# A change to a kernel

A Trainium2 kernel in raw Bass. Each change is traced through the code before it is run; then its result is given, and at the end why.

## The inputs

From the reference program:

~~~python
D_MODEL = 1024
BATCH = 1
SEQ = 256
DEPTH = 2
GRID_W = 64
CTX_LEN = 256
N_MIXERS = 2
GLA_HEADS = 4
GLA_DK = D_MODEL // 2
GLA_DV = D_MODEL
GLA_DK_HEAD = GLA_DK // GLA_HEADS
GLA_DV_HEAD = GLA_DV // GLA_HEADS
GLA_LOW_RANK = 16
GLA_GATE_NORM = 16.0
GLA_CHUNK = 64
ROPE_BASE = 10000.0
NA_HEADS = 16
NA_HEAD_DIM = D_MODEL // NA_HEADS
NA_KH = 8
NA_KW = 16
D_FF = 2816
CONV_W = 3
EPS = 1e-6
DEPTH_2 = 1
N_META = 16
D_MIX = D_MODEL
D_HYENA = D_MIX // 2
D_HGRN = D_MIX - D_HYENA
HYENA_ORDER = 2
SHORT_CONV = 3
FILTER_EMB = 33
FILTER_BANDS = (FILTER_EMB - 1) // 2
FILTER_HIDDEN = 64
DECAY_TARGET = 1e-2
FAST_DECAY_PCT = 0.3
SLOW_DECAY_PCT = 1.5
HGRN_HEAD_DIM = 128
HGRN_HEADS = D_HGRN // HGRN_HEAD_DIM
CHUNK = 64
N_GROUPS = 8
EXPERTS_PER_GROUP = 8
N_EXPERTS = N_GROUPS * EXPERTS_PER_GROUP
TOP_K = 2
D_EXPERT = D_MODEL // 2
MOE_BLOCK = 128
D_HYENA_PROJ = (HYENA_ORDER + 1) * D_HYENA
D_HGRN_PROJ = 5 * D_HGRN
D_IN_PROJ = D_HYENA_PROJ + D_HGRN_PROJ
def setup_inputs(seed=0):
    out = dict(first_inputs(seed))
    for name, value in second_inputs(seed + 1).items():
        if name != "x":
            out[name + "_2"] = value
    return out
def setup_inputs(seed=0):
    import zlib
    import numpy as np
    out = dict(_drawn_inputs(seed))
    spreads = {}
    factors = {'norm1_g': 3.395,
     'norm2_g': 3.411,
     'ffn_conv_b': 3.646,
     'gla_a_b': 3.18,
     'gla_norm_g': 5.121,
     'na_rpb': 7.567,
     'conv_b_2': 2.674,
     'filt_freq_2': 6.135,
     'hyena_norm_2': 5.34,
     'lb_fwd_2': 8.0,
     'lb_bwd_2': 8.0,
     'hgrn_norm_2': 6.954,
     'norm_mix_2': 3.166,
     'norm_ffn_2': 4.088,
     'norm_final_2': 5.642}
    for name, (base, spread) in spreads.items():
        noise = np.random.default_rng([zlib.crc32(name.encode()), seed]).standard_normal(out[name].shape)
        drawn = base * np.exp(spread * noise) if base else spread * noise
        out[name] = __import__('jax').numpy.asarray(drawn.astype(out[name].dtype))
    for name, factor in factors.items():
        out[name] = (out[name] * factor).astype(out[name].dtype)
    return out
~~~

## The kernel

This version passes the check below. Parts that the changes do not touch are left out, as marked.

~~~python
from contextlib import ExitStack
import numpy as np
import concourse.bass as bass
from concourse import mybir
F32 = mybir.dt.float32
F32R = mybir.dt.float32r
I32 = mybir.dt.int32
U32 = mybir.dt.uint32
ALU = mybir.AluOpType
ACT = mybir.ActivationFunctionType
AX_X = mybir.AxisListType.X
P = 128
D = 1024
DC = D // P
NT = 256
TT = 512
D_FF = 2816
FC = D_FF // P
HEADS = 4
# ... lines 20 to 22 left out
N_META = 16
T2 = N_META + NT
NFFT = 2 * T2
NF = T2 + 1
HY = 512
HC = HY // P
EMB, HID = 33, 64
# ... lines 30 to 44 left out
GATE_NORM = 16.0
FT = [(0, 128), (128, 128), (256, NF - 256)]
TTILE = [(0, 128), (128, 128), (256, T2 - 256)]
# ... lines 48 to 94 left out
def build(nc, d, out):
    ctx = ExitStack()
    with ctx:
# ... lines 98 to 107 left out
        S = Sems()
        pb = [ctx.enter_context(nc.psum_tensor(f"bank{i}", [P, 512], F32)) for i in range(8)]
# ... lines 110 to 113 left out
        sq = sb("sq", [P, 2, TT])
        rstd = sb("rstd", [P, TT])
# ... lines 116 to 139 left out
        def col(name, i, n=1, rows=P):
            o = COL[name][0] + i
            return cols[0:rows, o:o + n]
        ident = ka[:, 0:128]
# ... lines 144 to 195 left out
        xflat = xT[:, :, :].rearrange("p a b -> p (a b)")
        zT = hflat[:, 0:DC * T2].rearrange("p (a b) -> p a b", b=T2)
        h2T = xflat[:, 0:DC * T2].rearrange("p (a b) -> p a b", b=T2)
        w_dft = hflat[:, DC * T2:DC * T2 + 3 * 2 * NF].rearrange("p (a b) -> p a b", b=2 * NF)
        w_inv = xflat[:, DC * T2:DC * T2 + 6 * T2].rearrange("p (a b) -> p a b", b=T2)
        t = carve()
        y_cat, hy_u = t(DC, T2), t(12, T2)
        b2_at = t.at[0]
        q_q, q_k, q_lf, q_g, q_v = t(HEADS, T2), t(2 * HEADS, T2), t(2 * HEADS, T2), t(2, HY), t(3, HY)
# ... lines 205 to 210 left out
        t0 = carve(0)
        t.at[0] = q_at + DC * T2
        q_set = [(t0(2, T2), t0(2, T2), t0(2, NT), t0(2, NT), t(2, NT), t(2, NT))]
        assert t0.at[0] <= DC * T2
        f_a, f_h, f_z, f_w12, f_k = t(T2), t(T2), t(T2), t(2, HID), t(T2)
# ... lines 216 to 223 stand in the diff
        r_lg, r_t1, r_t2 = t(2, NG + NE), t(2, NE), t(2, NE)
        r_sm, r_oh, r_M = t(20, 2), t(6, 16), t(3, 2, NE)
        r_cnt, r_key, r_gate, r_kg, r_kx = t(7, NE), t(2, 2), t(2, 2), t(2, 2), t(2, 2)
        r_off, r_tab, r_cur, r_T = t(EXTRA), t(EXTRA + 1), t(1), t(4, P)
        assert t.at[0] <= DC * T2
# ... lines 229 to 271 left out
        f_hs, f_hd = [ring[r][:, 0:6 * HY].rearrange("p (o a b) -> p o a b", o=2, b=HY) for r in out2_ring]
# ... lines 273 to 280 left out
        class G:
            T, DV, m0, nc_, tail, scale, base = TT, 256, 0, 8, None, 1.0 / GATE_NORM, 0
# ... lines 283 to 289 left out
            v = staticmethod(lambda tt, p0, n, h, e: g_v[p0:p0 + n, tt, 256 * h + 128 * e:256 * h + 128 * e + 128])
            vv = staticmethod(lambda tt, p0, n, h: g_v[p0:p0 + n, tt, 256 * h:256 * h + 256])
            o = staticmethod(lambda h, e: g_qk[:, 4 * e + h, :])
            y = staticmethod(lambda h, e: g_qk[:, 4 * e + h, :])
            gain = staticmethod(lambda h, e: col("gng", e))
            gate = staticmethod(lambda h, e: g_sr[:, e, :])
            norm = staticmethod(lambda h: f"gla{h}")
        H_TILES = [(N_META, 128), (N_META + 128, 128), (0, N_META)]
# ... lines 298 to 303 stand in the diff
        def u_ahead(cf, hd):
            return hd * NU
        norms = {}
        seen = [0, 0]
        def two(h, dr):
            return 2 * (h % 2) + dr
        def norm_plan(name, chunks):
            norms[name] = (seen[0], seen[1])
# ... lines 312 to 314 left out
        for h in range(HEADS):
# ... lines 316 to 318 left out
        norm_plan("hyena", HC)
# ... lines 320 to 358 left out
        def _(pool):
            pool.dma_start(xT[:, :, :], d["xT"].rearrange("(c p) t -> p c t", p=P)).then_inc(S["xT_in"], 16)
            for i, n in enumerate((1024, 256, 128, 512)):
# ... lines 362 to 369 left out
            pool.wait_ge(S["zeroed"], 1)
            for i in range(2 * NA_H):
                if i >= 4:
                    pool.wait_ge(S["na_add"], i - 3)
                pool.dma_start(n_bias[:, i % 4, 0:NT], d["na_bias"][i // 2, i % 2]).then_inc(S[f"na_bias_in{i % 4}"], 16)
            pool.wait_ge(S["ffn_out_mm"], 2 * DC)
            pool.dma_start(zT[:, :, 0:N_META], d["metaT"].rearrange("(c p) t -> p c t", p=P)).then_inc(S["meta_in"], 16)
            pool.dma_start(f_z[0:EMB, :], d["k_zT"]).then_inc(S["filt_in"], 16)
            pool.dma_start(f_w12[0:EMB, 0, :], d["filt_w1_2"]).then_inc(S["filt_in"], 16)
            pool.dma_start(f_w12[0:HID, 1, :], d["filt_w2_2"]).then_inc(S["filt_in"], 16)
            pool.wait_ge(S["ffn_out_x"], 3 * DC)
            pool.dma_start(q_scan, d["k_scan2"][:, 0:2 * T2]).then_inc(S["b2_in"], 16)
            pool.dma_start(q_mask, d["k_scan2"][:, 2 * T2:2 * T2 + 2 * P].rearrange("p (a n) -> p a n", n=P)).then_inc(S["b2_in"], 16)
            pool.wait_ge(S["fin_h"], DC)
            for i, (t0, n) in enumerate(TTILE):
                pool.dma_start(w_dft[0:n, i, :], d["k_dft"][t0:t0 + n, :]).then_inc(S["dft_in"], 16)
# ... lines 386 to 399 stand in the diff
            pool.dma_start(wr, d["w_route"].rearrange("(c p) n -> p c n", p=P)).then_inc(S["route_in"], 16)
            pool.dma_start(gains, d["k_gains"]).then_inc(S["route_in"], 16)
        @block.tensor
        def _(pe):
# ... lines 404 to 407 left out
            def norm_chunk(name, c, chunks, bank, T, n):
                q0, _ = norms[name]
                pe.wait_ge(S["sq_ready"], q0 + c + 1)
                mm(pb[bank][:, 0:T], ON[n], sq[:, (q0 + c) % 2, 0:T], start=c == 0, stop=c == chunks - 1).then_inc(S["sq_used"], 1)
            def norm_sum(name, chunks, bank, T, n):
                for c in range(chunks):
                    norm_chunk(name, c, chunks, bank, T, n)
# ... lines 415 to 481 left out
            def ada_turn(g):
# ... lines 483 to 485 left out
                pe.transpose(ada_bank(g)[:, 0:P], ada_rows_sb[g // ADA_N][:, g % 2, :], ident).then_inc(S["ada_tr"], 1)
# ... lines 487 to 537 left out
            def scan_head(cf, hd):
# ... lines 539 to 545 left out
                if n >= 1:
                    pe.wait_ge(S["kd_cp"], n)
                if hd >= 3 and dr:
                    pe.wait_ge(S["rstd_ready"], norms[cf.norm(h - 1)][1] + 1)
# ... lines 550 to 552 left out
                if h >= 1:
                    pe.wait_ge(S["o_ev"], 2 * h)
# ... lines 555 to 557 left out
            def scan_norm(cf, h, hd):
                pe.wait_ge(S["kd_cp"], hd + 1)
                norm_sum(cf.norm(h), cf.DV // 128, 3, cf.T, cf.DV)
            def scan_updates(cf, hd):
                h, dr = hd // 2, hd % 2
                pe.wait_ge(S["kd_cp"], hd + 1)
                for i, c in enumerate(cf.order[dr][:-1]):
                    _, m, tt, p0 = cf.chunks[c]
# ... lines 566 to 570 left out
            def scan_out(cf, h):
                pe.wait_ge(S["att_cp"], 2 * h + 2)
                pe.wait_ge(S["state"], u_ahead(cf, 2 * h + 2))
                for e in range(cf.DV // 128):
                    if h >= 1 and e == 0:
                        pe.wait_ge(S["o_ev"], 2 * h)
# ... lines 577 to 606 left out
            pe.wait_ge(S["rstd_ready"], norms["n2_0"][1] + 1)
            ffn(0, TT, "n1_1")
            pe.wait_ge(S["rstd_ready"], norms["n1_1"][1] + 1)
# ... lines 610 to 671 left out
            pe.wait_ge(S["rstd_ready"], norms["n2_1"][1] + 1)
            ffn(1, NT, "fin")
            pe.wait_ge(S["ffn_out_x"], 3 * DC)
            pe.wait_ge(S["rstd_ready"], norms["fin"][1] + 1)
            norm_sum("mix", DC, 7, T2, 1024)
            pe.wait_ge(S["rstd_ready"], norms["mix"][1] + 1)
            def in2(slab, units, name, ev, prev, ahead=0):
                for u in range(units):
# ... lines 680 to 685 left out
                        pe.wait_ge(S[prev[0]], prev[1] - 3 + u)
                    for c in range(DC):
                        if slab + u == 0:
                            pe.wait_ge(S["h_lo"], 4 * DC + c + 1)
                        last = split_mm(pb[u % 4][:, 0:T2], wh[:, c, o:o + 128], wl[:, c, o:o + 128], h2_hi[:, c, :], h2_lo[:, c, :],
                                        c == 0, c == DC - 1)
                    last.then_inc(S[name], 1)
            in2(0, 12, "hy_mm", "hy_conv", None)
            pe.wait_ge(S["filt_in"], 48)
            mm(pb[4][0:HID, 0:T2], f_w12[0:EMB, 0, :], f_z[0:EMB, :], start=True, stop=True).then_inc(S["filt_mm"], 1)
            in2(3, 8, "hg_mm", "hg_ev", ("hy_conv", 12))
            in2(5, 4, "hg_mm", "hg_ev", ("hg_ev", 8), 8)
            pe.wait_ge(S["filt_sin"], 1)
            mm(pb[5][0:HID, 0:T2], f_w12[0:HID, 1, :], f_h[0:HID, :], start=True, stop=True).then_inc(S["filt_mm"], 1)
            pe.wait_ge(S["hg_ev"], 12)
            for k in range(12, 16):
                wh, wl = w_half[k % 3], half(place_r[FIRST["in2"] + k // 2], k % 2)
                pe.wait_ge(S["w_lo"], W_IN2 + k + 1)
                for u, (t0, m) in enumerate(H_TILES if k < 14 else H_TILES[:2]):
                    b = (u if k < 14 else 3 * (u + 1))
                    for c in range(DC):
                        last = split_mm(pb[b][0:m, 256 * (k % 2):256 * (k % 2) + 256], h2_hi[:, c, t0:t0 + m], h2_lo[:, c, t0:t0 + m],
                                        wh[:, c, :], wl[:, c, :], c == 0, c == DC - 1)
                    last.then_inc(S["hg_v_mm"], 1)
            def head_scores(h):
                tb, tm, tg, e2, e3, qe3 = q_set[h % 2]
                pe.wait_ge(S["decayed"], A_DECAYED + 5 * (h + 1))
                if h >= 1:
                    pe.wait_ge(S["att_cp"], A_ATT + h)
                late = CH // 2
                for dr in range(2):
                    for tt in range(2):
                        o, t0 = P * (2 * dr + tt), P * tt
                        x = late * (1 - dr)
                        mm(pb[2][:, o:o + P].rearrange("p (c n) -> p c n", n=CH)[:, :, x:x + late], e2[:, dr, t0:t0 + P],
                           tg[:, dr, t0:t0 + P].rearrange("p (c n) -> p c n", n=CH)[:, :, x:x + late], start=True, stop=True)
                        for c in range(2):
                            r0 = CH * c + late * dr
                            last = mm(pb[2][r0:r0 + late, o + r0:o + r0 + late], e2[:, dr, t0 + r0:t0 + r0 + late], tg[:, dr, t0 + r0:t0 + r0 + late],
                                      start=True, stop=True, skip_group_check=True)
                last.then_inc(S["att_mm"], 1)
                if h >= 1:
                    pe.wait_ge(S["kd_cp"], A_KD + h)
                    pe.wait_ge(S["state"], A_STATE + 7 * h)
                for dr in range(2):
                    for tt in range(2):
                        o, t0 = P * (2 * dr + tt), N_META + P * tt
                        pe.transpose(pb[3][:, o:o + P], tm[:, dr, t0:t0 + P], ident)
                pe.transpose(pb[5][0:N_META, 3 * P:4 * P], tm[:, 0, 0:N_META], ident).then_inc(S["kd_tr"], 1)
            def head_updates(h):
                pe.wait_ge(S["kd_cp"], A_KD + h + 1)
                v = q_v[:, :, P * h:P * h + P]
                mm(pb[4][:, 0:P], q_kdt[0:N_META, 4, :], v[0:N_META, 2, :], start=True, stop=True)
                for c, dr in ((0, 0), (1, 0), (2, 0), (3, 1), (2, 1), (1, 1)):
                    p0, (b, i) = CH * (c % 2), H_U[dr][c]
                    u = mm(pb[b][:, P * i:P * i + P], q_kdt[p0:p0 + CH, 2 * dr + c // 2, :], v[p0:p0 + CH, c // 2, :], start=True, stop=True)
                    if dr and c < 3:
                        u.then_inc(S["u_mm"], 1)
            def head_out(h):
# ... lines 745 to 750 left out
                for tt in range(2):
                    o = P * tt
                    for dr in range(2):
                        mm(bank[:, o:o + P], q_att[:, 2 * dr + tt, :], q_v[:, tt, P * h:P * h + P], start=dr == 0, stop=False, skip_group_check=True)
                    terms = [(c, dr, H_FROM[dr][c]) for dr in range(2) for c in (2 * tt, 2 * tt + 1) if c in H_FROM[dr]]
                    for i, (c, dr, st) in enumerate(terms):
                        r0 = CH * (c % 2)
                        last = mm(bank[r0:r0 + CH, o:o + P], qe3[:, dr, CH * c:CH * c + CH], q_S[:, st, :], start=False, stop=i == len(terms) - 1,
                                  skip_group_check=True)
                last.then_inc(S["o_mm"], 1)
            def filter_rows(g):
# ... lines 762 to 769 stand in the diff
                src = f_hs if i < 3 else f_hd
                pe.wait_ge(S["filt_hd"], 6)
                if g >= 2:
                    pe.wait_ge(S["spec_ev"], g - 1)
                for k, (t0, n) in enumerate(TTILE):
                    last = mm(pb[g % 2][0:m, :], w_dft[0:n, k, (i // 3) * NF + f0:(i // 3) * NF + f0 + m], src[0:n, od, k, :], start=k == 0, stop=k == 2)
# ... lines 776 to 784 stand in the diff
            filter_rows(2)
            head_scores(1)
            filter_rows(3)
            head_out(0)
# ... lines 789 to 811 stand in the diff
                for tt in range(2):
                    o = 256 * (h % 2) + P * tt
                    last = pe.transpose(pb[6 + h // 2][:, o:o + P], q_g[:, tt, P * h:P * h + P], ident)
# ... lines 815 to 857 stand in the diff
                for k in range(4):
                    last = mm(pb[b][:, :], y_cat[:, k, t0:t0 + P], w2[hf][:, k, :], start=False, stop=k == 3, skip_group_check=True)
                last.then_inc(S["proj_mm"], 1)
            for b, (i, hf) in enumerate(TH):
                pe.wait_ge(S["h2_set"], i + 6)
                for c in range(4):
                    last = pe.transpose(pb[4 + b][:, P * c:P * c + P], r_h2[:, i, 512 * hf + P * c:512 * hf + P * c + P], ident)
# ... lines 865 to 910 left out
            def combine_mm(buf, k, n):
                i, hf = TH[k]
                return mm(pb[(5, 6, 7, 5)[k]][:, :], r_SgT[0:n, buf, P * i:P * i + P], y_g[0:n, buf, 512 * hf:512 * hf + 512], start=True, stop=True)
            def gather(g, hf):
# ... lines 915 to 917 left out
                gather_mm(g % 2, hf, P).then_inc(S["xw_mm"], 1)
# ... lines 919 to 992 left out
        def _(act):
# ... lines 994 to 999 left out
            def A(out, in_, func, **kw):
                if func in TABLE_OF:
                    tables(TABLE_OF[func])
                return act.activation(out, in_, func, **kw)
# ... lines 1004 to 1011 left out
            def ada_condition(l):
                act.wait_ge(S["sc_zero"], l + 1)
                A(ada_sc[:, :, 0:2], col("c2", 0, 2 * DC).rearrange("p (c n) -> p c n", n=2), ACT.Silu).then_inc(S["sc_ready"], 1)
            def ada_read(g):
# ... lines 1016 to 1018 left out
                A(ada_rows_sb[g // ADA_N][:, g % 2, :], ada_rows_bank(g)[:, 0:P], ACT.Copy).then_inc(S["ada_row"], 1)
            ada_condition(0)
            def copies(n, mmsem, evsem, bank, dst, func=ACT.Copy, scale=None, ahead=0):
                for u in range(n):
# ... lines 1023 to 1025 left out
                    A(o, b, func, **({} if scale is None else {"scale": scale(u)})).then_inc(S[evsem], 1)
            def copy(mmsem, count, evsem, bank, dst, func=ACT.Copy, **kw):
                act.wait_ge(S[mmsem], count)
                A(dst, bank, func, **kw).then_inc(S[evsem], 1)
            def square(q0, c, s, made=None):
                if made:
                    act.wait_ge(S[made[0]], made[1] + made[2] * (c + 1))
                if q0 + c >= 2:
                    act.wait_ge(S["sq_used"], q0 + c - 1)
                A(sq[:, (q0 + c) % 2, 0:s.shape[1]], s, ACT.Square).then_inc(S["sq_ready"], 1)
            def squares(name, chunks, src, made=None):
                q0, _ = norms[name]
                for c in range(chunks):
                    square(q0, c, src(c), made)
            def root_factor(name, chunks, bank, T):
                q0, i = norms[name]
                tables(LOG_EXP)
                act.wait_ge(S["ones_set"], 6)
                act.wait_ge(S["sq_used"], q0 + chunks)
                if i >= 1:
                    act.wait_ge(S["norm_done"], i)
                A(rstd[:, 0:T], pb[bank][:, 0:T], ACT.Ln, bias=eps[:, 0:1]).then_inc(S["rstd_ln"], 1)
                act.wait_ge(S["rstd_ln"], i + 1)
                A(rstd[:, 0:T], rstd[:, 0:T], ACT.Exp, scale=-0.5).then_inc(S["rstd_ready"], 1)
            def h_rounded(k, c, T):
                act.wait_ge(S["mod_h"], DC * k + c + 1)
                A((h_hi if k else g_h_hi)[:, c, 0:T], hT[:, c, 0:T], ACT.Copy).then_inc(S["h_hi"], 1)
# ... lines 1053 to 1097 left out
            def ffn(l, T):
                if l == 0:
                    ada_condition(1)
                for i in range(FC):
# ... lines 1102 to 1107 left out
                    A(f_t1[:, i % 4, 0:T], pb[2 * i % 6][:, 0:T], ACT.Identity, bias=col("fcb", FC * l + i),
                      scale=col("fcw", (3 * l + 1) * FC + i)).then_inc(S["ffn_mid"], 1)
# ... lines 1110 to 1121 left out
            def gla_w_in_hi(k):
# ... lines 1123 to 1126 left out
                A(g_w_hi[k % 2], half(place[n], k % 2), ACT.Copy).then_inc(S["w_hi"], 1)
# ... lines 1128 to 1140 left out
            def gate_log(hd):
# ... lines 1142 to 1146 left out
                A(e2, pb[0][:, :], ACT.Abs, bias=col("gab", HEADS * dr + h)).then_inc(S["gl_act"], 1)
                act.wait_ge(S["gl_act"], 3 * hd + 1)
                A(e2, e2, ACT.Exp, scale=-1.0).then_inc(S["gl_act"], 1)
                act.wait_ge(S["gl_act"], 3 * hd + 2)
                A(e2, e2, ACT.Ln, bias=one1[:, 0:1]).then_inc(S["gl_act"], 1)
            def decays(cf, hd):
# ... lines 1153 to 1158 left out
                A(e2, tg, ACT.Exp, scale=-cf.scale).then_inc(S["decay"], 1)
                A(tg, tg, ACT.Exp, scale=cf.scale).then_inc(S["decay"], 1)
                a, b = cf.m0, cf.m0 + cf.nc_ * CH
                A(dk[:, a:b], dm[:, a:b], ACT.Exp, scale=-cf.scale).then_inc(S["decay"], 1)
                A(dm[:, a:b], dm[:, a:b], ACT.Exp, scale=cf.scale).then_inc(S["decay"], 1)
                if hd >= 4:
                    act.wait_ge(S["o_mm"], n // 2 - 1)
                A(cf.e3[:, two(h, dr), :], tb, ACT.Exp, scale=cf.scale).then_inc(S["decay"], 1)
                A(tm, tm, ACT.Exp, scale=cf.scale).then_inc(S["decay"], 1)
# ... lines 1168 to 1171 left out
                A(cf.e5[:, two(h, dr), 0:cf.nc_], v[:, :, CH - 1 if dr == 0 else 0], ACT.Exp, scale=cf.scale).then_inc(S["decay"], 1)
            def keys_turned(cf, hd):
# ... lines 1174 to 1179 left out
                last.then_inc(S["kd_cp"], 1)
            def scan_read(cf, h):
                act.wait_ge(S["o_mm"], h + 1)
                for e in range(cf.DV // 128):
                    A(cf.o(h, e), pb[6 + e][:, 0:cf.T], ACT.Copy).then_inc(S["o_ev"], 1)
                act.wait_ge(S["o_ev"], 2 * h + 2)
# ... lines 1186 to 1235 left out
            def na_exp(i):
                act.wait_ge(S["na_max"], i + 1)
                A(n_s[:, i % 3, :], n_s[:, i % 3, :], ACT.Exp, bias=n_mx[:, i % 3, 1:2], accum_out=n_rs[:, i % 3, 0:1]).then_inc(S["na_exp"], 1)
            def na_read(i):
# ... lines 1240 to 1242 left out
                A(n_o[p0:p0 + 64, h // 2, 128 * qt:128 * qt + 128], pb[4 + i % 2][p0:p0 + 64, 0:128], ACT.Copy).then_inc(S["na_o_ev"], 1)
            na_exp(0)
            for i in range(2 * NA_H):
# ... lines 1246 to 1250 left out
                A(n_pt[:, i % 2, :], pb[2 + i % 2][:, :], ACT.Copy).then_inc(S["na_pt"], 1)
# ... lines 1252 to 1266 left out
            for c in range(DC):
                act.wait_ge(S["mix_h"], c + 1)
                A(h2_hi[:, c, :], h2T[:, c, :], ACT.Copy).then_inc(S["h_hi"], 1)
# ... lines 1270 to 1272 left out
            for u in range(12):
# ... lines 1274 to 1276 left out
                A(hy_u[:, u, :], pb[u % 4][:, 0:T2], ACT.Identity, bias=col("cb2", u), scale=col("cw2", 12 + u)).then_inc(S["hy_mid"], 1)
# ... lines 1278 to 1283 left out
            act.wait_ge(S["filt_arg"], 1)
            A(f_h[0:HID, :], f_k[0:HID, :], ACT.Sin).then_inc(S["filt_sin"], 1)
# ... lines 1286 to 1295 left out
            def head_decays(h):
                tb, tm, tg, e2, e3, qe3 = q_set[h % 2]
                act.wait_ge(S["cum"], A_CUM + h + 1)
                if h >= 2:
                    act.wait_ge(S["att_mm"], A_ATT + h - 1)
                    act.wait_ge(S["state"], A_STATE + 7 * (h - 1))
                A(e2, tg, ACT.Exp, scale=-1.0).then_inc(S["decay"], 1)
                A(tg, tg, ACT.Exp).then_inc(S["decay"], 1)
                A(e3, main(tb), ACT.Exp).then_inc(S["decay"], 1)
                A(main(tm), main(tm), ACT.Exp).then_inc(S["decay"], 1)
                A(tm[:, 0, 0:N_META], tm[:, 0, 0:N_META], ACT.Exp).then_inc(S["decay"], 1)
            def head_keys(h):
                act.wait_ge(S["kd_tr"], A_KD + h + 1)
                if h >= 1:
                    act.wait_ge(S["u_mm"], A_U + 2 * h)
                A(q_kdt[0:N_META, 4, :], pb[5][0:N_META, 3 * P:4 * P], ACT.Copy)
                A(q_kdt[:, 0:4, :], pb[3][:, :].rearrange("p (a n) -> p a n", n=P), ACT.Copy).then_inc(S["kd_cp"], 1)
# ... lines 1313 to 1322 stand in the diff
                A(r, r, ACT.Exp, scale=-0.5).then_inc(S["o_ev"], 1)
            def spectrum_read(g):
                od, i = g // 6, g % 6
                m = FT[i % 3][1]
                act.wait_ge(S["spec_mm"], g + 1)
# ... lines 1328 to 1358 stand in the diff
                o = 256 * (h % 2)
                A(y_cat[:, HC + h, N_META:T2], pb[6 + h // 2][:, o:o + 256], ACT.Copy, scale=col("hgn", h)).then_inc(S["kd_cp"], 1)
            for od in range(2):
                for i, (t0, n) in enumerate(TTILE):
                    act.wait_ge(S["u_tr"], 3 * od + i + 1)
                    if od == 1 and i == 0:
# ... lines 1365 to 1373 stand in the diff
                i, hf = b // 2, b % 2
                act.wait_ge(S["h2_set"], b + 1)
                if b == 0:
                    act.wait_ge(S["sq_used"], seen[0])
                if b >= 2:
                    act.wait_ge(S["n_act"], b - 1)
                A(sq[:, hf, :], z_tok[:, i, 512 * hf:512 * hf + 512], ACT.Square, accum_out=n_acc[:, 0, b:b + 1]).then_inc(S["n_act"], 1)
            act.wait_ge(S["h2_set"], 5)
            A(n_rstd[:, 0, :], n_rstd[:, 0, :], ACT.Ln, bias=eps[:, 0:1], scale=1.0 / D).then_inc(S["n_act"], 1)
            act.wait_ge(S["n_act"], 5)
            A(n_rstd[:, 0, :], n_rstd[:, 0, :], ACT.Exp, scale=-0.5).then_inc(S["n_act"], 1)
            for i in range(2):
                act.wait_ge(S["h2_tr"], 2 * i + 1)
                A(r_h2T[:, 0:4, P * i:P * i + P], pb[4 + 2 * i][:, :].rearrange("p (c n) -> p c n", n=P), ACT.Copy).then_inc(S["h2T_act"], 1)
# ... lines 1388 to 1395 left out
            def gathered(g):
                act.wait_ge(S["xw_mm"], 2 * g + 1)
                A(e_xw[:, g % 2, 0:4, :], pb[6][:, :].rearrange("p (c n) -> p c n", n=P), ACT.Copy).then_inc(S["xw_cp0"], 1)
            def slots_turned(g):
# ... lines 1400 to 1402 left out
                A(r_SgT[:, g % 2, :], pb[5][:, 0:256], ACT.Copy).then_inc(S["sgt_cp"], 1)
            def expert(e):
# ... lines 1405 to 1420 left out
                for q in range(2):
                    A(y_g[32 * j:32 * j + 32, g % 2, 256 * q:256 * q + 256], pb[3 + b][32 * q:32 * q + 32, 0:256], ACT.Copy).then_inc(S["y_act"], 1)
# ... lines 1423 to 1438 left out
            for i in range(2):
                act.wait_ge(S["z_add"], 4 * NGRP - 2 + 2 * i)
                A(r_h2[:, i, :], z_tok[:, i, :], ACT.Square, accum_out=n_acc[:, 1, i:i + 1]).then_inc(S["n_act"], 1)
                act.wait_ge(S["n_act"], 7 + 3 * i)
                A(n_rstd[:, 1, i:i + 1], n_acc[:, 1, i:i + 1], ACT.Ln, bias=eps[:, 0:1], scale=1.0 / D).then_inc(S["n_act"], 1)
                act.wait_ge(S["n_act"], 8 + 3 * i)
                A(n_rstd[:, 1, i:i + 1], n_rstd[:, 1, i:i + 1], ACT.Exp, scale=-0.5).then_inc(S["n_act"], 1)
# ... lines 1446 to 1449 left out
        def _(dve):
            steps = [0]
            w_count = [0]
            def step(ins):
                steps[0] += 1
                ins.then_inc(S["dve_step"], 1)
                dve.wait_ge(S["dve_step"], steps[0])
            TTn, STT, TS = dve.tensor_tensor, dve.scalar_tensor_tensor, dve.tensor_scalar
            def rsq(name, T):
                q0, i = norms[name]
                dve.wait_ge(S["rstd_ready"], i + 1)
            def norm_mod(name, k, T):
                rsq(name, T)
                for c in range(DC):
                    TTn(hT[:, c, 0:T], xT[:, c, 0:T], rstd[:, 0:T], ALU.mult).then_inc(S["mod_xr"], 1)
                dve.wait_ge(S["mod_xr"], DC * (k + 1))
                dve.sem_inc(S["norm_done"], 1)
            def norm_plain(name, T, chunks, dst, src, gain, done):
                rsq(name, T)
                for c in range(chunks):
                    STT(out=dst(c), in0=src(c), scalar=gain(c), in1=rstd[:, 0:T], op0=ALU.mult, op1=ALU.mult).then_inc(S[done], 1)
# ... lines 1471 to 1570 left out
            def gate_min(hd):
# ... lines 1572 to 1576 left out
                TS(tm, pb[0][:, :], col("gab", HEADS * dr + h), 0.0, ALU.add, ALU.min).then_inc(S["gl_min"], 1)
# ... lines 1578 to 1614 left out
            def decayed(cf, hd):
# ... lines 1616 to 1619 left out
                for i, (b, x) in enumerate(((cf.e2[:, p, :], k), (cf.tg[:, p, :], q), (cf.dk[:, p, a:z], k[:, a:z]), (cf.dm[:, p, a:z], q[:, a:z]),
                                            (cf.e3[:, two(h, dr), :], q), (cf.tm[:, p, :], k))):
                    dve.wait_ge(S["decay"], 7 * n + i + 1)
                    if i in (2, 3):
                        STT(out=b, in0=b, scalar=1.0, in1=x, op0=ALU.min, op1=ALU.mult).then_inc(S["decayed"], 1)
# ... lines 1625 to 1641 left out
            def states(cf, hd):
                h, dr = hd // 2, hd % 2
                dve.wait_ge(S["decay"], 7 * (hd) + 7)
                od = cf.order[dr]
# ... lines 1646 to 1664 left out
            def sine_argument(i):
# ... lines 1666 to 1677 left out
                TS(k, k, 3.1415925, -3.1415925, ALU.min, ALU.max).then_inc(S["filt_arg"], 1)
# ... lines 1679 to 1764 left out
            def head_cumulate(h):
                tb, tm, tg, e2, e3, qe3 = q_set[h % 2]
                src = q_lf[:, 2 * h:2 * h + 2, :]
                if h >= 2:
                    dve.wait_ge(S["decay"], A_DECAY + 5 * (h - 1))
                    dve.wait_ge(S["att_mm"], A_ATT + h - 1)
                    dve.wait_ge(S["kd_tr"], A_KD + h - 1)
                step(dve.tensor_tensor_scan(tb.rearrange("p a b -> p (a b)"), q_scan, src.rearrange("p a b -> p (a b)"), 0.0, ALU.mult, ALU.add))
                b0, b1, m0, m1 = tb[:, 0, N_META:T2], tb[:, 1, N_META:T2], tm[:, 0, N_META:T2], tm[:, 1, N_META:T2]
                step(TTn(halves64(m1), at64(b1, CH - 1), halves64(b1), ALU.subtract))
                step(TTn(b1, m1, src[:, 1, N_META:T2], ALU.add))
                TTn(halves64(tg[:, 0, :]), halves64(b0), at64(b0, CH // 2), ALU.subtract)
                TTn(halves64(tg[:, 1, :]), halves64(b1), at64(b1, CH // 2 - 1), ALU.subtract)
                TTn(halves64(m0), at64(b0, CH - 1), halves64(b0), ALU.subtract)
                TTn(halves64(m1), at64(b1, 0), halves64(b1), ALU.subtract)
                TTn(tm[:, 0, 0:N_META], tb[:, 0, N_META - 1:N_META].to_broadcast([P, N_META]), tb[:, 0, 0:N_META], ALU.subtract).then_inc(S["cum"], 1)
            def head_decayed(h):
                tb, tm, tg, e2, e3, qe3 = q_set[h % 2]
                k, q = q_k[:, 2 * h:2 * h + 2, :], q_q[:, h:h + 1, N_META:T2].to_broadcast([P, 2, NT])
                if h >= 2:
                    dve.wait_ge(S["o_mm"], A_O + h - 1)
                for i, (o, a, b) in enumerate(((e2, e2, main(k)), (tg, tg, q), (qe3, e3, q), (main(tm), main(tm), main(k)),
                                               (tm[:, 0, 0:N_META], tm[:, 0, 0:N_META], k[:, 0, 0:N_META]))):
                    dve.wait_ge(S["decay"], A_DECAY + 5 * h + i + 1)
                    TTn(o, a, b, ALU.mult).then_inc(S["decayed"], 1)
# ... lines 1790 to 1797 left out
            def head_states(h):
# ... lines 1799 to 1808 left out
                for i in range(3):
                    dve.wait_ge(S["state"], n + 2 * i + 1)
                    STT(out=q_S[:, i + 1, :], in0=q_S[:, i, :], scalar=e3[:, 0, CH * i + CH - 1:CH * i + CH], in1=u_at(0, i),
                        op0=ALU.mult, op1=ALU.add).then_inc(S["state"], 1)
                    if i < 2:
                        dve.wait_ge(S["state"], n + 2 * i + 2)
                        c = 2 - i
                        STT(out=q_S[:, 5 + i, :], in0=q_S[:, 4 + i, :], scalar=e3[:, 1, CH * c:CH * c + 1], in1=u_at(1, c),
                            op0=ALU.mult, op1=ALU.add).then_inc(S["state"], 1)
            def head_gated(h):
                dve.wait_ge(S["o_ev"], A_EV + 4 * h + 4)
                for tt in range(2):
                    y = q_g[:, tt, P * h:P * h + P]
                    STT(out=y, in0=pb[6 + h % 2][:, P * tt:P * tt + P], scalar=q_n[:, 2 * h + tt:2 * h + tt + 1], in1=y, op0=ALU.mult, op1=ALU.mult)\
                        .then_inc(S["gate_y"], 1)
# ... lines 1824 to 1857 stand in the diff
            head_states(2)
            head_decayed(3)
            head_masked(3)
            head_gated(2)
            head_states(3)
            head_gated(3)
            for od in range(2):
                for i in range(3):
                    m = FT[i][1]
                    dve.wait_ge(S["dft_mm"], 3 * od + i + 1)
                    if od + i:
                        dve.wait_ge(S["yf"], 3 * od + i)
                    if od == 0 and i == 0:
# ... lines 1871 to 1878 stand in the diff
                    step(TTn(t1_, ui, hi, ALU.mult))
                    step(TTn(yf[0:m, i, :], t0_, t1_, ALU.subtract))
                    step(TTn(t0_, ur, hi, ALU.mult))
                    step(TTn(t1_, ui, hr, ALU.mult))
                    TTn(yf[0:m, 3 + i, :], t0_, t1_, ALU.add).then_inc(S["yf"], 1)
                for c in range(HC):
                    dve.wait_ge(S["idft_mm"], HC * od + c + 1)
# ... lines 1886 to 1892 stand in the diff
            for b in range(4):
                i, hf = b // 2, b % 2
                dve.wait_ge(S["proj_mm"], 2 * DC + b + 1)
                dve.tensor_copy(z_tok[:, i, 512 * hf:512 * hf + 512], pb[b][:, :]).then_inc(S["h2_set"], 1)
# ... lines 1897 to 1900 left out
            for i in range(2):
                STT(out=r_h2[:, i, :], in0=z_tok[:, i, :], scalar=n_rstd[:, 0, i:i + 1], in1=gains[:, 0, :], op0=ALU.mult, op1=ALU.mult).then_inc(S["h2_set"], 1)
# ... lines 1903 to 1985 left out
            def combined(k):
                i, hf = k // 2, k % 2
# ... lines 1988 to 2082 left out
            for i in range(2):
                dve.wait_ge(S["n_act"], 9 + 3 * i)
                dve.wait_ge(S["z_add"], 4 * NGRP - 2 + 2 * i)
                STT(out=r_h2[:, i, :], in0=z_tok[:, i, :], scalar=n_rstd[:, 1, i:i + 1], in1=gains[:, 1, :], op0=ALU.mult, op1=ALU.mult).then_inc(S["out_set"], 1)
# ... lines 2087 to 2105 left out
def constants():
# ... lines 2107 to 2142 left out
    win = np.exp(-t[:, None] * deltas[None, :]).astype(f)
# ... lines 2144 to 2179 left out
~~~

## The check

Each version is built for the chip and then run in the instruction-level simulator with its race detector on. The run must end, and the outputs must be finite and agree with the reference within bounds. A version can fail by a data race, a semaphore race, a deadlock, NaN or inf, wrong values, a read of memory that it has not written, or a refusal by the build. The simulator fills memory that was never written with NaN and refuses most reads of bytes that still belong to an earlier tile. The race detector takes semaphore waits and drains, with what follows from them, as order. Queue order serves between TensorE's matmuls and transposes, except in the row-tile case below; on another engine it does not order a compute instruction's write after an earlier compute instruction's read, whatever the distance. It also counts as data races, when nothing orders them, two engines on one PSUM bank and 32-partition quadrant, reads included; two matmuls from different row tiles of one tiling mode into one bank and quadrant; and two Pool instructions in which different Q7 cores both read or both write the same 16 partitions, the cores being counted from each operand's start partition. A wait on an engine's compute instruction covers its earlier compute instructions. Most reads of SBUF or PSUM bytes last written under another tensor's name are refused, padding included.

## Change 1, to the kernel above

~~~diff
--- before.py
+++ after.py
@@ -216,8 +216,9 @@
         assert t.at[0] <= w_at
         t.at[0] = w_at
         q_set.append((t(2, T2), t(2, T2), t(2, NT), t(2, NT), t(2, NT), t(2, NT)))
-        fw_s, fw_d = t(2, HY), t(2, HY)
-        win = xflat[:, 0:3 * HY].rearrange("p (a b) -> p a b", b=HY)
+        fw = t(2, HY)
+        f_hn = f_a
+        win = [sq[:, 0, :], sq[:, 1, :], rstd[:, :]]
         t = carve(b2_at)
         u_tok, yf = t(3, HY), t(6, HY)
         t = carve()
@@ -298,6 +299,7 @@
         A_CUM, A_DECAY, A_DECAYED, A_ATT, A_KD, A_U, A_STATE, A_O, A_EV, A_GATE = 8, 56, 48, 8, 8, 56, 56, 4, 8, 8
         H_U = [{0: (4, 1), 1: (5, 0), 2: (4, 2)}, {2: (4, 3), 3: (5, 1), 1: (5, 2)}]
         H_FROM = [{0: 0, 1: 1, 2: 2, 3: 3}, {2: 4, 1: 5, 0: 6}]
+        HY_BANKS = [((0, 1, 2), ((3, 4), (5, 6), (3, 4)), (0, 1, 2, 7)), ((4, 5, 6), ((0, 1), (2, 3), (0, 1)), (4, 5, 6, 3))]
         def main(x):
             return x[:, :, N_META:T2]
         NU = 7
@@ -386,14 +388,14 @@
             for i in range(6):
                 f0, n = FT[i % 3]
                 pool.dma_start(w_inv[0:n, i, :], d["k_idft"][(i // 3) * NF + f0:(i // 3) * NF + f0 + n, :]).then_inc(S["dft_in"], 16)
+            pool.wait_ge(S["mix_h"], DC)
+            pool.wait_ge(S["sq_used"], norms["hyena"][0])
+            for i, (t0, n) in enumerate(TTILE):
+                pool.dma_start(win[i][0:n, :], d["k_win"][t0:t0 + n, :]).then_inc(S["filt_in"], 16)
             pool.wait_ge(S["hg_v_mm"], 8)
             w3 = d["filt_w3_2"].rearrange("p (r o n) -> r p o n", r=2, n=HY)
-            pool.dma_start(fw_s[0:HID, :, :], w3[0]).then_inc(S["filt_in"], 16)
-            pool.dma_start(fw_s[HID:2 * HID, :, :], w3[1]).then_inc(S["filt_in"], 16)
-            pool.dma_start(fw_d[0:HID, :, :], w3[0]).then_inc(S["filt_in"], 16)
-            pool.wait_ge(S["hg_v_mm"], 10)
-            for i, (t0, n) in enumerate(TTILE):
-                pool.dma_start(win[0:n, i, :], d["k_win"][t0:t0 + n, :]).then_inc(S["filt_in"], 16)
+            for r in range(2):
+                pool.dma_start(fw[HID * r:HID * r + HID, :, :], w3[r]).then_inc(S["filt_in"], 16)
             pool.wait_ge(S["spec_mm"], 12)
             pool.wait_ge(S["o_mm"], A_O + HEADS)
             pool.dma_start(kr, d["k_route"]).then_inc(S["route_in"], 16)
@@ -762,8 +764,8 @@
                 od, (t0, n) = g // 3, TTILE[g % 3]
                 if g >= 1:
                     pe.wait_ge(S["filt_hd"], g)
-                mm(pb[0][0:n, :], f_h[:, t0:t0 + n], fw_s[:, od, :], start=True, stop=True)
-                mm(pb[1][0:n, :], f_h[:, t0:t0 + n], fw_d[:, od, :], start=True, stop=True).then_inc(S["filt3_mm"], 1)
+                mm(pb[0][0:n, :], f_h[:, t0:t0 + n], fw[:, od, :], start=True, stop=True)
+                mm(pb[1][0:n, :], f_hn[:, t0:t0 + n], fw[:, od, :], start=True, stop=True).then_inc(S["filt3_mm"], 1)
             def spectrum(g):
                 od, i = g // 6, g % 6
                 f0, m = FT[i % 3]
@@ -776,9 +778,9 @@
                 last.then_inc(S["spec_mm"], 1)
             pe.wait_ge(S["hg_v_ev"], 5)
             head_scores(0)
-            pe.wait_ge(S["filt_in"], 9 * 16)
-            pe.wait_ge(S["filt_sin"], 4)
-            pe.wait_ge(S["filt_arg"], 3)
+            pe.wait_ge(S["filt_in"], 8 * 16)
+            pe.wait_ge(S["filt_sin"], 5)
+            pe.wait_ge(S["filt_arg"], 4)
             filter_rows(0)
             filter_rows(1)
             head_updates(0)
@@ -789,23 +791,24 @@
             head_updates(1)
             filter_rows(4)
             filter_rows(5)
-            head_scores(2)
             head_out(1)
             pe.wait_ge(S["dft_in"], 9 * 16)
             spectrum(0)
             spectrum(1)
-            head_updates(2)
+            head_scores(2)
             spectrum(2)
             spectrum(3)
+            head_updates(2)
+            spectrum(4)
             head_scores(3)
             head_out(2)
-            spectrum(4)
             spectrum(5)
+            spectrum(6)
             head_updates(3)
-            spectrum(6)
             spectrum(7)
+            spectrum(8)
             head_out(3)
-            for g in range(8, 12):
+            for g in range(9, 12):
                 spectrum(g)
             for h in range(HEADS):
                 pe.wait_ge(S["gate_y"], A_GATE + 2 * HEADS)
@@ -815,43 +818,56 @@
                 last.then_inc(S["kd_tr"], 1)
             pe.wait_ge(S["spec_ev"], 12)
             for od in range(2):
-                if od:
-                    pe.wait_ge(S["hy_z"], HC)
-                for i, (t0, n) in enumerate(TTILE):
+                turn_b, dft_b, inv_b = HY_BANKS[od]
+                for c in range(HC):
+                    if od:
+                        pe.wait_ge(S["hy_z"], c + 1)
+                    for i, (t0, n) in enumerate(TTILE):
+                        last = pe.transpose(pb[turn_b[i]][0:n, 128 * c:128 * c + 128], hy_u[:, c, t0:t0 + n], ident)
+                        if c == HC - 1:
+                            last.then_inc(S["u_tr"], 1)
+                def transform(i):
+                    f0, m = FT[i]
+                    if i == 2:
+                        pe.wait_ge(S["yf"], 3 * od + 1)
+                    if i == 1 and not od:
+                        pe.wait_ge(S["kd_cp"], A_KD + HEADS + 2)
+                    for ri in range(2):
+                        for k, (t0, n) in enumerate(TTILE):
+                            last = mm(pb[dft_b[i][ri]][0:m, :], w_dft[0:n, k, ri * NF + f0:ri * NF + f0 + m], u_tok[0:n, k, :], start=k == 0, stop=k == 2)
+                    last.then_inc(S["dft_mm"], 1)
+                def back(i):
+                    m = FT[i][1]
+                    pe.wait_ge(S["yf"], 3 * od + i + 1)
                     for c in range(HC):
-                        last = pe.transpose(pb[i][0:n, 128 * c:128 * c + 128], hy_u[:, c, t0:t0 + n], ident)
-                    last.then_inc(S["u_tr"], 1)
-                for i in range(3):
-                    f0, m = FT[i]
-                    pe.wait_ge(S["u_cp"], 3 * od + 3)
-                    for ri in range(2):
-                        b = 3 + 2 * (i % 2) + ri
-                        g = 3 * od + i
-                        if i == 2 or od:
-                            pe.wait_ge(S["yf"], 3 * od + (i - 1 if i == 2 else 0))
-                        if i == 1 and not od:
-                            pe.wait_ge(S["kd_cp"], A_KD + HEADS + 2)
-                        for k, (t0, n) in enumerate(TTILE):
-                            last = mm(pb[b][0:m, :], w_dft[0:n, k, ri * NF + f0:ri * NF + f0 + m], u_tok[0:n, k, :], start=k == 0, stop=k == 2)
-                    last.then_inc(S["dft_mm"], 1)
-                pe.wait_ge(S["yf"], 3 * od + 3)
-                for c in range(HC):
-                    for i in range(6):
-                        f0, m = FT[i % 3]
-                        last = mm(pb[c][:, 0:T2], yf[0:m, i, 128 * c:128 * c + 128], w_inv[0:m, i, :], start=i == 0, stop=i == 5)
-                    last.then_inc(S["idft_mm"], 1)
-            pe.wait_ge(S["hy_z"], 2 * HC)
-            pe.wait_ge(S["kd_cp"], A_KD + 2 * HEADS)
-            norm_sum("hyena", HC, 7, T2, 512)
+                        if c == HC - 1 and i == 0 and not od:
+                            pe.wait_ge(S["kd_cp"], A_KD + 2 * HEADS)
+                        for ri in range(2):
+                            last = mm(pb[inv_b[c]][:, 0:T2], yf[0:m, 3 * ri + i, 128 * c:128 * c + 128], w_inv[0:m, 3 * ri + i, :],
+                                      start=i + ri == 0, stop=i == 2 and ri == 1)
+                        if i == 2:
+                            last.then_inc(S["idft_mm"], 1)
+                pe.wait_ge(S["u_cp"], 3 * od + 3)
+                transform(0)
+                transform(1)
+                back(0)
+                transform(2)
+                back(1)
+                back(2)
             w2 = [got(FIRST["out2"] + hf) for hf in range(2)]
             TH = [(i, hf) for i in range(2) for hf in range(2)]
-            for b, (i, hf) in enumerate(TH):
+            def residual_and_scan(b):
+                i, hf = TH[b]
                 t0 = N_META + P * i
                 for c in range(4):
                     last = mm(pb[b][:, P * c:P * c + P], zT[:, 4 * hf + c, t0:t0 + P], ident, start=c == 0, stop=False, skip_group_check=True)
                 last.then_inc(S["z_mm"], 1)
                 for k in range(4, DC):
                     mm(pb[b][:, :], y_cat[:, k, t0:t0 + P], w2[hf][:, k, :], start=False, stop=False, skip_group_check=True)
+            residual_and_scan(0)
+            norm_sum("hyena", HC, 7, T2, 512)
+            for b in range(1, 4):
+                residual_and_scan(b)
             pe.wait_ge(S["hyena_y"], HC)
             for b, (i, hf) in enumerate(TH):
                 t0 = N_META + P * i
@@ -1313,10 +1329,8 @@
             def head_norm(h):
                 r = q_n[:, 2 * h:2 * h + 2]
                 act.wait_ge(S["o_mm"], A_O + h + 1)
-                if h == 0:
-                    act.wait_ge(S["sq_used"], norms["hyena"][0])
                 for tt in range(2):
-                    A(sq[:, tt, 0:P], pb[6 + h % 2][:, P * tt:P * tt + P], ACT.Square, accum_out=r[:, tt:tt + 1]).then_inc(S["o_ev"], 1)
+                    A(f_z[:, 0:P], pb[6 + h % 2][:, P * tt:P * tt + P], ACT.Square, accum_out=r[:, tt:tt + 1]).then_inc(S["o_ev"], 1)
                 act.wait_ge(S["o_ev"], A_EV + 4 * h + 2)
                 A(r, r, ACT.Ln, bias=eps[:, 0:1], scale=1.0 / P).then_inc(S["o_ev"], 1)
                 act.wait_ge(S["o_ev"], A_EV + 4 * h + 3)
@@ -1328,31 +1342,31 @@
                 A(spec[od][0:m, i, :], pb[g % 2][0:m, :], ACT.Copy).then_inc(S["spec_ev"], 1)
             head_decays(0)
             act.wait_ge(S["filt_arg"], 2)
-            A(f_h[0:HID, :], f_k[0:HID, :], ACT.Sin).then_inc(S["filt_sin"], 1)
-            A(f_h[HID:2 * HID, :], f_k[0:HID, :], ACT.Sin).then_inc(S["filt_sin"], 1)
+            for o, sign in ((f_h, 1.0), (f_hn, -1.0)):
+                A(o[0:HID, :], f_k[0:HID, :], ACT.Sin).then_inc(S["filt_sin"], 1)
+                A(o[HID:2 * HID, :], f_k[0:HID, :], ACT.Sin, scale=sign).then_inc(S["filt_sin"], 1)
             for i in range(2):
                 copy("hg_v_mm", 9 + i, "hg_v_ev", pb[3 + 3 * i][:, :], q_g[:, i, :], func=ACT.Silu)
             tables(LOG_EXP)
-            act.wait_ge(S["filt_in"], 9 * 16)
-            A(fw_d[HID:2 * HID, :, :], fw_s[HID:2 * HID, :, :], ACT.Copy, scale=-1.0).then_inc(S["filt_sin"], 1)
+            head_decays(1)
             head_keys(0)
-            head_decays(1)
             head_keys(1)
             head_norm(0)
             head_decays(2)
-            head_keys(2)
             head_norm(1)
             spectrum_read(0)
             spectrum_read(1)
+            head_keys(2)
             head_decays(3)
             spectrum_read(2)
             spectrum_read(3)
+            spectrum_read(4)
             head_keys(3)
             head_norm(2)
-            for g in range(4, 8):
+            for g in range(5, 9):
                 spectrum_read(g)
             head_norm(3)
-            for g in range(8, 12):
+            for g in range(9, 12):
                 spectrum_read(g)
             for h in range(HEADS):
                 act.wait_ge(S["kd_tr"], A_KD + HEADS + 2 * (h // 2) + 2)
@@ -1365,9 +1379,8 @@
                         act.wait_ge(S["dft_mm"], 3)
                     if od == 0 and i == 0:
                         act.wait_ge(S["spec_mm"], 12)
-                    A(u_tok[0:n, i, :], pb[i][0:n, :], ACT.Copy).then_inc(S["u_cp"], 1)
-            act.wait_ge(S["hy_z"], 2 * HC)
-            squares("hyena", HC, lambda c: hy_u[:, c, :])
+                    A(u_tok[0:n, i, :], pb[HY_BANKS[od][0][i]][0:n, :], ACT.Copy).then_inc(S["u_cp"], 1)
+            squares("hyena", HC, lambda c: hy_u[:, c, :], ("hy_z", HC, 1))
             root_factor("hyena", HC, 7, T2)
             tables(LOG_EXP)
             for b in range(4):
@@ -1824,34 +1837,35 @@
             def filter_read(g):
                 od, (t0, n) = g // 3, TTILE[g % 3]
                 dve.wait_ge(S["filt3_mm"], g + 1)
-                TTn(f_hs[0:n, od, g % 3, :], pb[0][0:n, :], win[0:n, g % 3, :], ALU.mult)
-                TTn(f_hd[0:n, od, g % 3, :], pb[1][0:n, :], win[0:n, g % 3, :], ALU.mult).then_inc(S["filt_hd"], 1)
+                TTn(f_hs[0:n, od, g % 3, :], pb[0][0:n, :], win[g % 3][0:n, :], ALU.mult)
+                TTn(f_hd[0:n, od, g % 3, :], pb[1][0:n, :], win[g % 3][0:n, :], ALU.mult).then_inc(S["filt_hd"], 1)
             dve.wait_ge(S["b2_in"], 32)
             dve.wait_ge(S["hg_lf"], 1)
             head_cumulate(0)
             sine_argument(1)
             half_lo(15, "in2")
             head_decayed(0)
-            dve.wait_ge(S["filt_sin"], 3)
-            dve.memset(f_h[HID:2 * HID, 0:1], 0.0).then_inc(S["filt_arg"], 1)
+            dve.wait_ge(S["filt_sin"], 5)
+            for o in (f_h, f_hn):
+                dve.memset(o[HID:2 * HID, 0:1], 0.0).then_inc(S["filt_arg"], 1)
             dve.wait_ge(S["hg_v_mm"], 10)
             step(dve.memset(q_att, 0.0))
             head_cumulate(1)
-            dve.wait_ge(S["filt_in"], 9 * 16)
+            dve.wait_ge(S["filt_in"], 8 * 16)
             filter_read(0)
             head_masked(0)
             filter_read(1)
             head_decayed(1)
             head_states(0)
             filter_read(2)
-            head_cumulate(2)
             head_masked(1)
             filter_read(3)
             head_states(1)
-            head_decayed(2)
             filter_read(4)
+            head_cumulate(2)
             filter_read(5)
             head_gated(0)
+            head_decayed(2)
             head_cumulate(3)
             head_masked(2)
             head_gated(1)
@@ -1871,8 +1885,7 @@
                         dve.wait_ge(S["spec_ev"], 12)
                     if od == 1 and i == 0:
                         dve.wait_ge(S["idft_mm"], HC)
-                    b = 3 + 2 * (i % 2)
-                    ur, ui = pb[b][0:m, :], pb[b + 1][0:m, :]
+                    ur, ui = [pb[b][0:m, :] for b in HY_BANKS[od][1][i]]
                     hr, hi = spec[od][0:m, i, :], spec[od][0:m, 3 + i, :]
                     t0_, t1_ = hy_tmp[0:m, 0, :], hy_tmp[0:m, 1, :]
                     step(TTn(t0_, ur, hr, ALU.mult))
@@ -1886,7 +1899,7 @@
                     if od == 0 and c == 0:
                         dve.wait_ge(S["u_tr"], 3)
                     v = hy_u[:, c, :]
-                    step(STT(out=v, in0=v, scalar=col("skip", HC * od + c), in1=pb[c][:, 0:T2], op0=ALU.mult, op1=ALU.add))
+                    step(STT(out=v, in0=v, scalar=col("skip", HC * od + c), in1=pb[HY_BANKS[od][2][c]][:, 0:T2], op0=ALU.mult, op1=ALU.add))
                     TTn(v, v, hy_u[:, 4 * (od + 1) + c, :], ALU.mult).then_inc(S["hy_z"], 1)
             dve.wait_ge(S["hy_z"], 2 * HC)
             norm_plain("hyena", T2, HC, lambda c: y_cat[:, c, :], lambda c: hy_u[:, c, :], lambda c: col("hyn", c), "hyena_y")
~~~

### Trace

1. The hunks in the diff's order:
 - Layout: `fw_s`, `fw_d` become one `fw`; `f_hn = f_a`; `win` moves to `sq[:, 0]`, `sq[:, 1]`, `rstd`.
 - `HY_BANKS` gives turn, DFT and inverse banks for each order.
 - Pool: the three `k_win` loads move ahead of `hg_v_mm`, behind `mix_h` and `sq_used`; two `fw` loads follow. All count on `filt_in`.
 - `filter_rows`: second product takes `f_hn` with `fw`.
 - PE waits: `filt_in` 128, `filt_sin` 5, `filt_arg` 4.
 - PE order of scores, updates and spectra changes.
 - Hyena DFT and inverse are interleaved as `transform` and `back`, over new banks.
 - The output residual starts before `norm_sum("hyena")`.
 - `head_norm` junk goes to `f_z[:, 0:P]`, and its `sq_used` wait is removed.
 - ACT: four Sin calls, no negated weight copy, new order; `u_tok` reads and squares change.
 - DVE: `win[i]`, two memsets, new order, new banks.

2. Shapes of `win`. `sq` is `[P, 2, 512]` and `rstd` is `[P, 512]`, while `HY` is 512. Rows are 128, 128 and 16. Widths match. Who else uses `sq` and `rstd` then? The last `rstd` readers before the loads are the DVE instructions of the mix norm, covered by `mix_h >= DC`. The `sq` readers are PE's mix sums, covered by `sq_used >= norms["hyena"][0]`, the chunk count of all norms before hyena. Later, squares for hyena wait `hy_z >= HC + c + 1`, long after `filter_read(5)` on DVE. Closed.

3. The filter sign. Before, `fw_d` held the negated second half. Now `f_hn[0:HID]` is sin(k), and `f_hn[HID:2*HID]` is Sin with `scale=-1.0`, that is -sin(k), against the same `fw`. The difference is preserved. `f_a` is scratch of the sine argument at most; ACT waits `filt_arg >= 2`, and a wait on an engine's compute instruction covers its earlier compute instructions. `filt_sin` is 1 + 4 = 5 and `filt_arg` is 2 + 2 = 4, as waited. The memsets zero column 0 of both upper halves. Closed.

4. The count of `filt_in`. First group: `f_z`, two parts of `f_w12`: 3 × 16 = 48. Then three `k_win` loads reach 96, two `fw` loads reach 128 = `8 * 16`. The totals agree. There is also an intermediate wait, on PE after `in2(0, 12, ...)`: `pe.wait_ge(S["filt_in"], 48)`, followed by the matmul reading `f_w12` and `f_z`. Can other increments meet it?
 Before the change, every later `filt_in` load sat behind `pool.wait_ge(S["hg_v_mm"], 8)`, which PE increments only after passing that wait.
 Now the `k_win` loads need `mix_h >= DC` and `sq_used >= norms["hyena"][0]`. `mix_h` comes from DVE and also gates ACT's `h2_hi` copies ahead of `in2(0, ...)`. `sq_used` reaches its value in `norm_sum("mix", ...)`, before `in2(0, ...)`. Neither condition follows PE's wait at 48.
 Pool's own waits after the first three loads are `ffn_out_x`, `fin_h`, `mix_h` and `sq_used`; none of the printed ones is on `filt_in`, and all the Pool lines in that interval are printed.

5. Does issue order on Pool save it? The Trainium skill's DMA page says that two DMAs through the same engine are not ordered, that nothing orders DMAs across the 16 engines, and that in-flight DMAs sharing a semaphore can fill each other's counts. With six loads possibly in flight, 48 can be made from `k_win` increments while `f_z` or `f_w12` has not landed. PE meets the wait after 12 units of `in2`, ample time for those increments to be there. This is a wait that different increments can meet, present however the run is timed.

6. `head_norm`. `f_z` was last read by the first filter matmul; ACT has waited `filt_arg >= 1`, which lies behind it. Two consecutive ACT writes, tt = 0 and tt = 1, now hit the same `f_z[:, 0:P]` with no wait between. Elsewhere the code guards such a rewrite (`if b >= 2: act.wait_ge(S["n_act"], b - 1)`). The stated rule names only writes after reads, so this stays a possible race, later in time than step 5.

7. Order and deadlock, first trips. ACT does `head_decays(1)` (needs `cum` of head 1); DVE reaches `head_cumulate(1)` after `filt_sin` 5 and `hg_v_mm` 10, neither needing head 1's decay. `head_keys(0)` follows and feeds `head_updates(0)`. DVE `head_decayed(2)` sits after `head_gated(0)`; ACT gives `head_decays(2)` after `head_norm(0)`, fed by `head_out(0)`. PE `spectrum(2)` needs `spec_ev` 1, and ACT reads spectra 0 and 1 before `head_keys(2)`. `spectrum(6)` needs `spec_ev` 5, given by `spectrum_read(4)` before `head_keys(3)`. No cycle appears.

8. Banks for od = 0: turn 0, 1, 2; DFT (3, 4), (5, 6), (3, 4); inverse 0, 1, 2, 7. `transform(2)` waits `yf` 1 before reusing 3 and 4. Inverse banks 0 to 2 were read by ACT and `u_cp` 3 is waited. Bank 7 waits `kd_cp >= A_KD + 2 * HEADS`. Closed.

9. Banks for od = 1: turn 4, 5, 6; DFT (0, 1), (2, 3), (0, 1); inverse 4, 5, 6, 3. PE runs `transform(0)`, `transform(1)` into 2 and 3, then `back(0)`, which waits only `yf >= 3*1 + 0 + 1 = 4`. At c = 3 it writes `pb[3]` with `start=True`. DVE for i = 1 reads `ui` from `pb[3]`, and marks completion only with `yf` 5. Nothing orders PE's write after those reads. This is a definite PSUM data race on bank 3 and can also spoil the imaginary part. It comes in the second hyena order, far behind the `filt_in` wait.

10. The output part. `residual_and_scan(0)` writes bank 0; in od = 1, DFT i = 2 used bank 0, and `back(2)` waited `yf` 6 before PE gets there. Banks 1 and 2 are likewise done. Bank 3 of the last inverse is read by DVE before `hy_z` 8, and `norm_sum("hyena")` waits for squares made after it, ahead of b = 3. Closed.

11. Two faults stand firm: the `filt_in` wait at 48 that the moved `k_win` loads can satisfy, and the bank 3 overlap in the second order. The ACT rewrite of `f_z` is weaker. The `filt_in` wait is met first, at the first filter matmul, well before any hyena DFT. The forecast is a semaphore race, with a data race as the alternative if the detector were to treat the Pool loads as ordered.

Verdict before the run: it fails with a semaphore race (chance of passing: 3 in 100).

### Result

The version failed with a semaphore race.

~~~text
SemaphoreRace: PE (I-8104) waits for semaphore $142 filt_in >= 48, which can be met by Pool (I-762) (incremented it to 16), Pool (I-763) (incremented it to 32), Pool (I-764) (incremented it to 48) and also by Pool (I-780) (incremented it to 64), Pool (I-781) (incremented it to 80), Pool (I-782) (incremented it to 96): on hardware the wait may pass after either.
~~~

## Trying a fix

Steps 4 and 5 found it: Pool's I-780 to I-782, the `k_win` loads, can meet PE I-8104's 48 instead of I-762 to I-764. Pool must itself await 48 before those loads, which keeps them early. Steps 9 and 6 name two further missing waits, also mended.

~~~diff
--- before.py
+++ after.py
@@ -389,4 +389,5 @@
                 f0, n = FT[i % 3]
                 pool.dma_start(w_inv[0:n, i, :], d["k_idft"][(i // 3) * NF + f0:(i // 3) * NF + f0 + n, :]).then_inc(S["dft_in"], 16)
+            pool.wait_ge(S["filt_in"], 48)
             pool.wait_ge(S["mix_h"], DC)
             pool.wait_ge(S["sq_used"], norms["hyena"][0])
@@ -841,4 +842,6 @@
                     pe.wait_ge(S["yf"], 3 * od + i + 1)
                     for c in range(HC):
+                        if c == HC - 1 and i == 0 and od:
+                            pe.wait_ge(S["yf"], 3 * od + 2)
                         if c == HC - 1 and i == 0 and not od:
                             pe.wait_ge(S["kd_cp"], A_KD + 2 * HEADS)
@@ -1331,4 +1334,6 @@
                 act.wait_ge(S["o_mm"], A_O + h + 1)
                 for tt in range(2):
+                    if tt:
+                        act.wait_ge(S["o_ev"], A_EV + 4 * h + 1)
                     A(f_z[:, 0:P], pb[6 + h % 2][:, P * tt:P * tt + P], ACT.Square, accum_out=r[:, tt:tt + 1]).then_inc(S["o_ev"], 1)
                 act.wait_ge(S["o_ev"], A_EV + 4 * h + 2)
~~~

The later increments now follow the three that PE counts, so 48 has one meaning. Before bank 3 is rewritten, `yf` 5 is awaited; its DVE work needs only `transform(1)`, already issued, so no cycle arises. The second square waits for the first through `o_ev`. The remaining risk is a hidden reuse of `sq`, `rstd`, `f_a` or `f_z` in the parts left out, or a fault in the new order. Chance of passing: 80 in 100.

The patched version passed the check.

The run confirms a version with all three waits; none was tested alone, and none ran on a chip. The `filt_in` wait cures the reported fault and keeps the `k_win` loads ahead of `hg_v_mm`, but not ahead of the first three landing. The sentence that Pool "must" await 48 is too strong: a semaphore of their own for the `k_win` loads, with the readers' waits changed to match, would also keep them out of PE's count (not run). The text above the patch calls step 6's wait "missing", which is unproven. The forecast's "needs only `transform(1)`" omits DVE's own `yf` 4; `back(0)` has already waited for that count, so the wait still closes no cycle.

## Why change 1 failed

An increment that a wait does not count is safe when ordered after that wait, or after the increments it counts. Before the change, `pool.wait_ge(S["hg_v_mm"], 8)` gave the first order, since PE raises `hg_v_mm` only past its wait. After it, the `k_win` loads follow neither PE's wait nor the landing of the first three loads, and the message names their increments as able to meet 48. The DMA page of the Trainium skill says that DMAs in flight on one semaphore can fill each other's counts. A chip could thus read `f_z` or `f_w12` before it lands (not run).

The trace in hindsight. The forecast before the change's run was right. Step 4 decided it, by asking what else could meet the wait for 48 and finding `hg_v_mm` gone as the gate; step 5 added the DMA ordering rule. Step 3 guesses at `f_a` ("scratch of the sine argument at most"), and step 2's account of who uses `sq` and `rstd` and step 4's "`mix_h` comes from DVE" rest partly on left-out lines.

The failing result settles only the `filt_in` wait. Step 9's overlap follows from the printed code, but no run showed it: the patched version waits for `yf` 5 before bank 3 is written. Step 6's doubt stays unsettled, because the patched version puts a wait between the two squares and was not run without it.

To carry over. When DMA loads are moved earlier, list every wait on their semaphore and check that every increment a wait does not count is still ordered after that wait or after the increments it counts. The wait that used to gate the moved loads may have been what gave that order.
